# A change to a kernel

A Trainium2 kernel in raw Bass. Each change is traced through the code before it is run; then its result is given, and at the end why.

## The inputs

From the reference program:

~~~python
D_MODEL = 1024
BATCH = 1
SEQ = 1024
DEPTH = 1
DEC_BATCH = 8
DEC_SEQ = 8
PAST_LEN = 1024
PAGE_SIZE = 128
D_CONV = D_MODEL // 2
CONV_WIDTH = 3
N_HEADS = 8
HEAD_DIM = 64
D_ATT = N_HEADS * HEAD_DIM
D_FF = 4 * D_MODEL
Q_BLOCK = 128
RMS_EPS = 1e-6
SB_BIAS_INIT = -8.0
SPLIT_POINTS = (D_CONV, 2 * D_CONV, 3 * D_CONV,
                3 * D_CONV + D_ATT, 3 * D_CONV + 2 * D_ATT, 3 * D_CONV + 3 * D_ATT,
                3 * D_CONV + 3 * D_ATT + D_MODEL)
D_IN = 3 * D_CONV + 3 * D_ATT + 2 * D_MODEL
kernel_name = "hybrid_shortconv_stickbreaking_step"
_drawn_inputs = setup_inputs
def setup_inputs(seed: int = 0) -> dict:
    key = jax.random.key(seed)
    ks = jax.random.split(key, 20)
    n_pages = PAST_LEN // PAGE_SIZE
    n_used = DEC_BATCH * n_pages
    n_pool = n_used + n_used // 4
    f32 = jnp.float32
    x_prompt = jax.random.normal(ks[0], (BATCH, SEQ, D_MODEL), f32)
    x_sample = jax.random.normal(ks[1], (DEC_BATCH, DEC_SEQ, D_MODEL), f32)
    cache_k = jax.random.normal(ks[2], (DEPTH, n_pool, PAGE_SIZE, N_HEADS, HEAD_DIM), f32)
    cache_v = jax.random.normal(ks[3], (DEPTH, n_pool, PAGE_SIZE, N_HEADS, HEAD_DIM), f32)
    state_conv = jax.random.normal(ks[4], (DEPTH, DEC_BATCH, CONV_WIDTH - 1, D_CONV), f32)
    page_table = jax.random.permutation(ks[5], n_pool)[:n_used].astype(jnp.int32).reshape(DEC_BATCH, n_pages)
    norm1_w = 1.0 + 0.02 * jax.random.normal(ks[6], (DEPTH, D_MODEL), f32)
    w_in = jax.random.normal(ks[7], (DEPTH, D_MODEL, D_IN), f32) * D_MODEL ** -0.5
    conv_w = jax.random.normal(ks[8], (DEPTH, CONV_WIDTH, D_CONV), f32) * CONV_WIDTH ** -0.5
    w_proj_conv = jax.random.normal(ks[9], (DEPTH, D_CONV, D_MODEL), f32) * D_CONV ** -0.5
    w_proj_attn = jax.random.normal(ks[10], (DEPTH, D_ATT, D_MODEL), f32) * D_ATT ** -0.5
    att_bias = SB_BIAS_INIT + 0.1 * jax.random.normal(ks[16], (DEPTH, N_HEADS), f32)
    w_out = jax.random.normal(ks[11], (DEPTH, D_MODEL, D_MODEL), f32) * D_MODEL ** -0.5
    norm2_w = 1.0 + 0.02 * jax.random.normal(ks[12], (DEPTH, D_MODEL), f32)
    w_up = jax.random.normal(ks[13], (DEPTH, D_MODEL, D_FF), f32) * D_MODEL ** -0.5
    w_down = jax.random.normal(ks[14], (DEPTH, D_FF, D_MODEL), f32) * D_FF ** -0.5
    norm_f_w = 1.0 + 0.02 * jax.random.normal(ks[15], (D_MODEL,), f32)
    return {"x_prompt": x_prompt, "x_sample": x_sample, "cache_k": cache_k, "cache_v": cache_v,
            "state_conv": state_conv, "page_table": page_table, "norm1_w": norm1_w, "w_in": w_in,
            "conv_w": conv_w, "w_proj_conv": w_proj_conv, "w_proj_attn": w_proj_attn,
            "att_bias": att_bias, "w_out": w_out,
            "norm2_w": norm2_w, "w_up": w_up, "w_down": w_down, "norm_f_w": norm_f_w}
def setup_inputs(seed=0):
    import zlib
    import numpy as np
    out = dict(_drawn_inputs(seed))
    spreads = {}
    factors = {'cache_k': 5.94,
     'cache_v': 4.694,
     'w_proj_attn': 4.687,
     'att_bias': 8.0,
     'norm2_w': 3.39,
     'norm_f_w': 2.846}
    for name, (base, spread) in spreads.items():
        noise = np.random.default_rng([zlib.crc32(name.encode()), seed]).standard_normal(out[name].shape)
        drawn = base * np.exp(spread * noise) if base else spread * noise
        out[name] = __import__('jax').numpy.asarray(drawn.astype(out[name].dtype))
    for name, factor in factors.items():
        out[name] = (out[name] * factor).astype(out[name].dtype)
    return out
~~~

## The kernel

This version passes the check below. Parts that the changes do not touch are left out, as marked.

~~~python
from contextlib import ExitStack
import concourse.bass as bass
from concourse import mybir
F32 = mybir.dt.float32
F32R = mybir.dt.float32r
I32 = mybir.dt.int32
ALU = mybir.AluOpType
ACT = mybir.ActivationFunctionType
P = 128
EPS = 1e-6
Z_MAX = 40.0
MASKED = -1e30
Q, K, V, C, U, B = range(6)
GRAN = 4
N_CONST = 6
N_EARLY, N_STEPS = 5, 79
CONV_STEPS = 7
def ds(start, size):
    return bass.ds(start, size)
def hybrid_layer(nc, x_prompt, x_sample, cache_k, cache_v, state_conv, page_table, norm1_w, w_in, conv_w,
                 w_proj_conv, w_proj_attn, att_bias, w_out, norm2_w, w_up, w_down, norm_f_w,
                 y_prompt, y_sample, k_prompt, v_prompt, conv_prompt, k_sample, v_sample, conv_sample):
    _, SEQ, D = x_prompt.shape
    NSEQ, NEW, _ = x_sample.shape
    _, N_POOL, PAGE, NH, HD = cache_k.shape
    N_PAGES = page_table.shape[1]
    DC = state_conv.shape[3]
    D_FF = w_up.shape[2]
    SMP = NSEQ * NEW
    NTOK = SEQ + SMP
    KT = D // P
    NB = SEQ // P
    NPAIR = NH * HD // P
    PAST = N_PAGES * PAGE
    KEYS = PAST + SMP
    NQ = D_FF // D
    NITER = NSEQ // 2
    assert PAGE == P and 2 * HD == P and DC == NPAIR * P and NB == 8 and PAST == 8 * P and 2 * NEW * NSEQ == P
    CH = [(0, 364), (364, 728), (728, NTOK)]
    COL = {Q: 3 * DC, K: 3 * DC + D // 2, V: 3 * DC + D, C: DC, U: 2 * DC, B: 0}
    COL_GC, COL_GA = 3 * DC + 3 * NH * HD, 3 * DC + 3 * NH * HD + D
# ... lines 42 to 52 left out
    def rows(w):
        return w.rearrange("o (k p) n -> p (o k) n", p=P)
    win, wpc, wpa, wo, wup, wdn = map(rows, (w_in, w_proj_conv, w_proj_attn, w_out, w_up, w_down))
    ctx = ExitStack()
    with ctx:
        cursor = [(nc.sbuf_base + 31) // 32 * 32]
        def place(name, shape, dt, at=None):
            size = 4
            for n in shape[1:]:
                size *= n
            off = cursor[0] if at is None else at
            if at is None:
                cursor[0] += (size + 31) // 32 * 32
            return nc.alloc_sbuf_tensor_at(name, shape, dt, offset=off)
        ident = place("ident", [P, P], F32)
        identr = place("identr", [P, P], F32R)
# ... lines 69 to 82 left out
        WIDE = KT * NTOK
# ... lines 84 to 97 left out
        CW = 364
        sgc, sga = place("sgc", [P, NTOK], F32), place("sga", [P, NTOK], F32)
        ssq = place("ssq", [P, NTOK], F32, r4)
        sqt = place("sqt", [P, CW], F32, r4 + 4 * NTOK)
        CWB = -(-4 * CW // 32) * 32
        XIN = r4 + 4 * NTOK + CWB
        xin = place("xin", [P, (NB + 1) * P], F32, XIN)
        tt = [place(f"tt{s}", [P, CW], F32, r4 + s * CWB) for s in range(2)]
        ts_ = [place(f"ts{s}", [P, CW], F32, r4 + (2 + s) * CWB) for s in range(2)]
        rms = place("rms", [P, NTOK], F32, r4 + 4 * CWB)
        assert max(XIN + 4 * (NB + 1) * P, r4 + 4 * CWB + 4 * NTOK) <= nc.sbuf_usable_end
        NY = 3
        yst = [place(f"yst{s}", [P, D], F32, r1 + s * 4 * D) for s in range(NY)]
        sqf = place("sqf", [P, D], F32, r1 + NY * 4 * D)
        wfb = place("wfb", [P, D], F32, r2)
        cursor[0] = r2
        qs = place("qs", [P, NPAIR * SMP], F32)
        ks = place("ks", [P, NPAIR * SMP], F32)
        vs = place("vs", [SMP, NPAIR * P], F32)
        scratch = cursor[0]
        qh, ql = place("qh", [P, SEQ], F32R), place("ql", [P, SEQ], F32R)
        kh, kl = place("kh", [P, NTOK], F32R), place("kl", [P, NTOK], F32R)
        vhl = place("vhl", [P, NB * 2 * P], F32R)
        NV = 2 + SEQ + NSEQ * (2 + NEW)
        vcu = place("vcu", [P, NV], F32)
        NZ, NT = 4, 4
        zc = [place(f"zc{s}", [P, SEQ], F32) for s in range(NZ)]
        sp = [place(f"sp{s}", [P, SEQ], F32) for s in range(2)]
        th = [place(f"th{s}", [P, 512], F32R) for s in range(NT)]
        tl = [place(f"tl{s}", [P, 512], F32R) for s in range(NT)]
        stage = [place(f"stage{s}", [P, GRAN * P], F32) for s in range(2)]
        otmp = place("otmp", [P, 2 * P], F32)
        assert cursor[0] <= nc.sbuf_usable_end, cursor[0] - nc.sbuf_usable_end
        cursor[0] = scratch
        cache = [place(f"cache{s}", [P, GRAN * NPAIR * P], F32) for s in range(4)]
        ROWS = NPAIR * 2 * NEW
        NWIN = 2 * NPAIR
        WIN = P + 2 * NEW
        qblk = place("qblk", [P, NWIN * WIN], F32)
        kct = [place(f"kct{s}", [P, NPAIR * 512], F32) for s in range(2)]
        zs_c = place("zs_c", [P, KEYS], F32)
        sp_s = place("sp_s", [P, KEYS], F32)
        swT = place("swT", [P, (N_PAGES + 1) * P], F32)
        so = [place(f"so{s}", [ROWS, NPAIR * P], F32) for s in range(2)]
# ... lines 142 to 146 left out
        def f32(t):
            return t.bitcast(F32)
        def blocks(t, n=P):
            return t.rearrange("p (k n) -> p k n", n=n)
        ps = ctx.enter_context(nc.psum_tensor("ps", [P, 8 * 512], F32))
        X_BANK = [2 + 2 * (b % 3) for b in range(NB + 1)]
        def bank(b, a=0, e=512):
            return ps[:, b * 512 + a:b * 512 + e]
        ZB, TURN, AVB = 3, 5, 7
        credits = []
        def sem(name, credit=0):
            s = ctx.enter_context(nc.semaphore(name))
            if credit:
                credits.append((s, credit))
            return s
# ... lines 162 to 173 left out
        dense_free = sem("dense_free", 3)
        evac_hi = sem("evac_hi")
# ... lines 176 to 217 left out
        UNITS = 2 * NB
        UNIT = [(h, t) for top in range(NB - 1, 0, -2) for h in range(2) for t in (top, top - 1)]
        def width(u):
            return (UNIT[u][1] + 1) * P
        def groups(u):
            n = width(u) // P
            return [(a, min(a + GRAN, n)) for a in range(0, n, GRAN)]
        order = []
        dense = iter([(k, c) for k in range(6) for c in range(3)])
        def dense_step():
            order.append(("dense", *next(dense)))
        def unit_slot(n):
            def has(u):
                return 0 <= u < UNITS
            if has(n + 1):
                order.append(("logits", n + 1))
            if has(n):
                order.append(("softplus", n))
            if has(n - 1):
                order.append(("suffix", n - 1))
            if has(n - 3):
                order.extend(("low", n - 3, j) for j in range(len(groups(n - 3))))
            if has(n + 1):
                order.append(("cap", n + 1))
            if has(n - 1):
                order.append(("weights", n - 1))
            if has(n - 4):
                order.append(("out", n - 4))
            if taps:
                order.append(taps.pop(0))
            dense_half(n)
            if has(n - 2):
                order.extend(("turn", n - 2, j) for j in range(len(groups(n - 2))))
            if has(n - 3):
                order.extend(("av", n - 3, j) for j in range(len(groups(n - 3))))
        FIRST, LAST = 2, UNITS + 3
        N_LATE = 8
        late, taps = [], []
        def work(n):
            return 2 * P + sum(width(u) for u in (n + 1, n - 1, n - 2, n - 3) if 0 <= u < UNITS)
        total = sum(work(n) for n in range(FIRST, LAST + 1))
        def dense_half(n):
            seen = sum(work(m) for m in range(FIRST, n + 1))
            while n >= FIRST and len(late) < 2 * N_LATE and seen * 2 * N_LATE >= (len(late) + 1) * total * 0.84:
                half = len(late) % 2
                chunk = next(dense) if half == 0 else late[-1][1:]
                late.append((("first_half", "second_half")[half], *chunk))
                if late[-1] == ("first_half", B, 1):
                    order.extend(taps)
                    taps.clear()
                order.append(late[-1])
                if late[-1] == ("first_half", B, 0):
                    taps.extend(("conv", w) for w in range(3))
        for _ in range(7):
            dense_step()
        order.append(("k_out", 0))
        unit_slot(-1)
        dense_step()
        order += [("k_out", 1), ("k_out", 2)]
        unit_slot(0)
        dense_step()
        unit_slot(1)
        dense_step()
        order += [("v_out", j) for j in range(3)]
        for n in range(2, LAST + 1):
            unit_slot(n)
        assert next(dense, None) is None
        TURNS = [e for e in order if e[0] in ("k_out", "v_out", "turn")]
        turn_no = {e: n for n, e in enumerate(TURNS)}
        N_TURN = len(TURNS)
        W_TURNS = [e for e in order if e[0] == "turn"]
        w_no = {e: n for n, e in enumerate(W_TURNS)}
        N_W = len(W_TURNS)
        assert N_TURN % 2 == 0 and N_W % NT == 0 and UNITS % NZ == 0
        N_DENSE = 18
        P1_DENSE = NPAIR * N_DENSE
        S_TURNS = 4 * GRAN + 3 + 2
        K_TURNS = 4 * GRAN
        BY_DVE = [t < 4 or t % 2 == 1 for t in range(4 * GRAN)]
        DVE_PAGES = sum(BY_DVE)
        ACT_PAGES = 4 * GRAN - DVE_PAGES
        def kct_copied(eng, j, t):
            if BY_DVE[t]:
                eng.wait_ge(kct_dve, j * DVE_PAGES + sum(BY_DVE[:t + 1]) + 2)
            else:
                eng.wait_ge(kct_act, j * ACT_PAGES + t + 1 - sum(BY_DVE[:t + 1]) + 2)
        def key_use(j):
            return 0 if isinstance(j, int) and j == 0 else j * 2 - 1
        def value_use(j, last):
            return 2 * NITER - 1 if last else j * 2 + 2
        def newest_keys(j, last):
            return j if last else j + 1
        def out_use(j):
            return 0 if isinstance(j, int) and j == 0 else j - 1
        def turns_before(j):
            return 0 if isinstance(j, int) and j == 0 else S_TURNS - K_TURNS
        def s_weights_turned(j, last):
            return j * S_TURNS + (K_TURNS if last else 2 * K_TURNS)
# ... lines 316 to 328 left out
        def apart(eng):
            eng.sem_inc(passed, 1)
        def p1a_done(eng):
            eng.wait_ge(o_made, NPAIR * NB + 1)
            eng.wait_ge(dense_free, P1_DENSE + 3)
            eng.wait_ge(turned_used, NPAIR * N_W + NT)
            for s in range(2):
                eng.wait_ge(stage_out[s], 48 * NPAIR + 1)
            eng.wait_ge(cu_out, 16 * (1 + NSEQ) * NPAIR + 1)
        block = ctx.enter_context(nc.Block())
        @block.sync
        def _(sp_):
            def weight_tile(t, slot, views, wait):
                sp_.wait_ge(w_split, wait)
                apart(sp_)
                dst = blocks(raw[slot])
                for half, view in enumerate(views):
                    sp_.dma_start(dst[:, half * 4:half * 4 + 4, :], view).then_inc(raw_in[slot], 16)
            def halves(w, k0, col):
                return [w[:, k0 + 4 * s:k0 + 4 * s + 4, ds(col, P)] for s in range(2)]
# ... lines 349 to 352 left out
            def store_rows(i, tile, j):
                s = (3 * (tile == V) + j) % 2
                sp_.wait_ge(stage_made, i * 6 + 3 * (tile == V) + j + 1)
                apart(sp_)
                prompt, sample = kv_out[tile]
                if j < 2:
                    sp_.dma_start(prompt[:, j * GRAN:(j + 1) * GRAN, ds(i * P, P)], blocks(stage[s])).then_inc(stage_out[s], 16)
                else:
                    sp_.dma_start(sample[:, ds(i * P, P)], stage[s][0:SMP, 0:P]).then_inc(stage_out[s], 16)
            with sp_.Fori(0, NPAIR) as i:
                for k in (Q, K):
                    weight_tile(None, k % 2, halves(win, 0, i * P + COL[k]), i * 6 + k + 1)
                for e in order:
# ... lines 366 to 370 left out
                    if e[0] == "v_out":
                        store_rows(i, V, e[1])
                        if e[1] == 2:
                            sp_.wait_ge(turn_full, i * N_TURN + turn_no[("v_out", 2)] + 1)
                            apart(sp_)
                            with nc.allow_non_contiguous_dma(reason="two columns per sequence"):
                                for b in range(NSEQ):
                                    a = 2 + SEQ + b * (2 + NEW)
                                    sp_.dma_start(vcu[:, a:a + 2].rearrange("p (o w) -> p o w", o=1),
                                                  st[ds(i * P, P), b:b + 1, :]).then_inc(state_in, 16)
                sp_.wait_ge(dense_free, i * N_DENSE + 3 * U + 3 + 3)
                apart(sp_)
                with nc.allow_non_contiguous_dma(reason="two rows per sequence"):
# ... lines 384 to 394 left out
            def page_groups(j, src, use, first=False):
                for g in range(4):
                    if first and g == 2:
                        p1a_done(sp_)
                    sp_.wait_ge(page_used, use * 4 + g + 1)
                    apart(sp_)
                    numbers = [sp_.value_load(pages[0:1, ds(j * (2 * N_PAGES) + g * GRAN + n, 1)]) for n in range(GRAN)]
                    for n, page in enumerate(numbers):
                        sp_.dma_start(cache[g][:, n * NPAIR * P:(n + 1) * NPAIR * P].rearrange("p (o n) -> p o n", o=1),
                                      src[ds(page, 1), :, :].rearrange("o p n -> p o n")).then_inc(page_in[g], 16)
# ... lines 405 to 455 left out
            def step(ins):
                steps[0] += 1
                ins.then_inc(const_step, 1)
                pool.wait_ge(const_step, steps[0])
# ... lines 460 to 467 left out
            def split(t2, s, used):
                pool.wait_ge(raw_in[s], t2 * 32 + 32)
                if used is not None:
                    pool.wait_ge(*used)
                apart(pool)
                g.tensor_copy(wh[s][:, :], raw[s][:, :]).then_inc(w_hi, 1)
                return s
            def split_lo(s, t):
                pool.wait_ge(w_hi, t + 1)
                apart(pool)
                g.tensor_tensor(wl[s][:, :], raw[s][:, :], f32(wh[s][:, :]), ALU.subtract).then_inc(w_split, 1)
# ... lines 479 to 505 left out
            def p2_tile(j, n, used):
                split(j * 3 + (T0 + n // 2), n % 2, used)
                split_lo(n % 2, j * 6 + (2 * T0 + n))
            def p2_rest(j):
                p2_tile(j, 2, (gate_done, j * 12 + 3))
                p2_tile(j, 3, (gate_done, j * 12 + 6))
                p2_tile(j, 4, (proj_done, j * 6 + 3))
                p2_tile(j, 5, (gate_done, j * 12 + 9))
# ... lines 514 to 528 left out
        def _(pe):
            mm, tr = nc.tensor.matmul, nc.tensor.transpose
            def product(out, w, lo_w, ks, mov_h, mov_l, cols, first=True, last=True):
                n = len(ks)
                for a, k in enumerate(ks):
                    x = slice(k * NTOK + cols[0], k * NTOK + cols[1])
                    for m, (lhs, rhs) in enumerate(((w, mov_h), (w, mov_l), (lo_w, mov_h))):
                        ins = mm(out, lhs[:, k * P:(k + 1) * P], rhs[:, x], start=(first and a == 0 and m == 0),
                                 stop=(last and a == n - 1 and m == 2))
                return ins
            def width_of(c):
                return CH[c][1] - CH[c][0]
# ... lines 541 to 551 left out
            def p1a(i):
                def turn_bank(e):
                    n = turn_no[e]
                    last = TURNS[n - 2]
                    if n < 2 or last[0] == "turn":
                        pe.wait_ge(tl_made, i * N_W + (n if n < 2 else w_no[last] + 1 + 1) + 1)
                    else:
                        pe.wait_ge(stage_made, i * 6 + 3 * (last[0] == "v_out") + last[1] + 1)
                    return TURN + n % 2
                for e in order:
                    if e[0] == "dense":
                        _, k, c = e
                        d = 3 * k + c
                        pe.wait_ge(w_split, i * 6 + k + 1 + 2)
                        pe.wait_ge(dense_free, i * N_DENSE + d + 1)
                        if k == Q:
                            pe.wait_ge(xl_done, -(-CH[c][1] // P))
                        product(bank(c, 0, width_of(c)), wh[k % 2], wl[k % 2], range(KT), xh, xl, CH[c]).then_inc(dense_done, 1)
                    elif e[0] == "first_half":
                        _, k, c = e
                        pe.wait_ge(w_split, i * 6 + k + 1 + 2)
                        pe.wait_ge(dense_free, i * N_DENSE + 3 * k + c + 1)
                        product(bank(c, 0, width_of(c)), wh[k % 2], wl[k % 2], range(KT // 2), xh, xl, CH[c], last=False)
                    elif e[0] == "second_half":
                        _, k, c = e
                        product(bank(c, 0, width_of(c)), wh[k % 2], wl[k % 2], range(KT // 2, KT), xh, xl, CH[c],
                                first=False).then_inc(dense_done, 1)
                    elif e[0] == "k_out":
                        tb = turn_bank(e) * 512
                        pe.wait_ge(dense_free, i * N_DENSE + 3 * K + 3 + 3)
                        for b in range(GRAN * e[1], min(GRAN * e[1] + GRAN, NB + 1)):
                            n = P if b < NB else SMP
                            out = ps[0:n, tb + (b % GRAN) * P:tb + (b % GRAN) * P + P]
                            mm(out, kh[:, b * P:b * P + n], identr[:, :], start=True, stop=False)
                            ins = mm(out, kl[:, b * P:b * P + n], identr[:, :], start=False, stop=True)
                        ins.then_inc(turn_full, 1)
                    elif e[0] == "v_out":
                        tb = turn_bank(e) * 512
                        pe.wait_ge(dense_free, i * N_DENSE + 3 * V + 3 + 3)
                        apart(pe)
                        for b in range(GRAN * e[1], min(GRAN * e[1] + GRAN, NB + 1)):
                            n = P if b < NB else SMP
                            ins = tr(ps[0:n, tb + (b % GRAN) * P:tb + (b % GRAN) * P + P], vcu[:, b * P:b * P + n], ident[:, :])
                        ins.then_inc(turn_full, 1)
                    elif e[0] == "logits":
                        u = e[1]
                        h, t = UNIT[u]
                        r = slice(h * HD, h * HD + HD)
                        pe.wait_ge(zc_ready, i * UNITS + u + 1)
                        if u == 0:
                            pe.wait_ge(dense_free, i * N_DENSE + 3 * K + 3 + 3)
                        for a in range(0, width(u), 512):
                            z = min(width(u), a + 512)
                            for m, (x, y) in enumerate(((qh, kh), (qh, kl), (ql, kh))):
                                ins = mm(ps[:, ZB * 512 + a:ZB * 512 + z], x[r, t * P:(t + 1) * P], y[r, a:z],
                                         start=(m == 0), stop=(m == 2))
                        ins.then_inc(z_full, 1)
                    elif e[0] == "turn":
                        u, (a, z) = e[1], groups(e[1])[e[2]]
                        tb = turn_bank(e)
                        if e[2] == 0:
                            pe.wait_ge(w_made, i * UNITS + u + 1)
                        for j in range(a, z):
                            ins = tr(bank(tb, (j - a) * P, (j - a + 1) * P), zc[u % NZ][:, j * P:(j + 1) * P], ident[:, :])
                        ins.then_inc(turn_full, 1)
                    elif e[0] == "av":
                        u, (a, z) = e[1], groups(e[1])[e[2]]
                        h, t = UNIT[u]
                        key = ("turn", u, e[2])
                        s = w_no[key] % NT
                        if e[2] == 0 and u % 2 == 0:
                            pe.wait_ge(o_made, i * NB + u // 2 + 1)
                        pe.wait_ge(tl_made, i * N_W + w_no[key] + 1 + 2)
                        if u == 0:
# ... lines 626 to 676 left out
            def values(j, last):
                def turn_weights(t):
                    if t < 2:
                        kct_copied(pe, newest_keys(j, last), 4 * GRAN - 2 + t)
                    else:
                        pe.wait_ge(swt_made, j * 3 + 1)
                    apart(pe)
                    for b in range(GRAN * t, min(GRAN * (t + 1), N_PAGES + 1)):
                        m = P if b < N_PAGES else SMP
                        ins = tr(ps[0:m, (TURN + t % 2) * 512 + (b % GRAN) * P:(TURN + t % 2) * 512 + (b % GRAN) * P + P],
                                 zs_c[:, b * P:b * P + m], ident[:, :])
                    ins.then_inc(s_turned, 1)
                def page_sums(n, half):
                    g = 2 * n + half
                    if n == 0:
                        pe.wait_ge(swt_made, j * 3 + half + 1)
                    pe.wait_ge(page_in[g], value_use(j, last) * 64 + 64)
                    for a in range(GRAN):
                        at = (half * GRAN + a) * P + n * ROWS
                        ins = mm(ps[0:ROWS, n * 512:(n + 1) * 512], swT[:, at:at + ROWS],
                                 cache[g][:, a * NPAIR * P:(a + 1) * NPAIR * P], start=(half == 0 and a == 0), stop=False)
                    ins.then_inc(page_used, 1)
                def new_sum(n):
                    if n == 0:
                        pe.wait_ge(swt_made, j * 3 + 3)
                        apart(pe)
                    at = N_PAGES * P + n * ROWS
                    mm(ps[0:ROWS, n * 512:(n + 1) * 512], swT[0:SMP, at:at + ROWS], vs[:, :], start=False, stop=True).then_inc(so_full, 1)
                def turn_outputs(n):
                    pe.wait_ge(so_copied, j * 2 + n + 1)
                    apart(pe)
                    for p in range(NPAIR):
                        ins = tr(bank(TURN + n, p * ROWS, (p + 1) * ROWS), so[n][:, p * P:(p + 1) * P], ident[0:ROWS, 0:ROWS])
                    ins.then_inc(s_turned, 1)
# ... lines 711 to 751 left out
            def plain_tile(slot, tile_no, first_step, mov_h, mov_l, ready=None):
                pe.wait_ge(w_split, tile_no)
                for c in range(3):
                    pe.wait_ge(step_free, first_step + c + 1)
                    if ready is not None:
                        pe.wait_ge(ready[0], ready[1] + c)
                    product(bank(3 * slot + c, 0, width_of(c)), wh[slot], wl[slot], range(KT), mov_h, mov_l, CH[c]).then_inc(step_done, 1)
            with pe.Fori(0, KT // 2) as j:
                for h in range(2):
                    def turn_x(g):
                        n = 3 * h + g
                        pe.wait_ge(xt_free, j * 6 + n + 1)
                        apart(pe)
                        for b in range(GRAN * g, min(GRAN * g + GRAN, NB + 1)):
                            m = P if b < NB else SMP
                            ins = tr(bank(6 + n % 2, (b % GRAN) * P, (b % GRAN) * P + m), xin[0:m, b * P:(b + 1) * P], ident[0:m, 0:m])
                        ins.then_inc(xt_turned, 1)
# ... lines 769 to 781 left out
            for c in range(3):
# ... lines 783 to 785 left out
                if c == 2:
                    pe.wait_ge(rms_root, 1)
                mm(bank(6 + c % 2, 0, width_of(c)), ones[:, :], ssq[:, CH[c][0]:CH[c][1]], start=True, stop=True).then_inc(rms_sum, 1)
            base += KT
            with pe.Fori(0, NQ) as g:
# ... lines 791 to 809 left out
        def _(act):
            A = nc.scalar.activation
# ... lines 812 to 819 left out
            def root(b):
                n, r = (P if b < NB else SMP), stat[b]
                act.wait_ge(x_in[b // 2], 16)
                if b == 0:
                    act.wait_ge(const_step, N_EARLY)
                else:
                    act.wait_ge(x_squared, b)
                A(sq0[0:n, :], xr[0:n, b * D:(b + 1) * D], ACT.Square, accum_out=r[0:n, 0:1]).then_inc(x_squared, 1)
                act.wait_ge(x_squared, b + 1)
                A(r[0:n, 1:2], r[0:n, 0:1], ACT.Sqrt, scale=1.0 / D, bias=eps[0:n, 0:1]).then_inc(x_root, 1)
            root(0)
            root(1)
            for b in range(NB + 1):
                if b + 2 <= NB:
                    root(b + 2)
                n, at = (P if b < NB else SMP), X_BANK[b] * 512
                act.wait_ge(x_turned, b + 1)
                A(blocks(xh, NTOK)[:, :, b * P:b * P + n], blocks(ps[:, at:at + D])[:, :, 0:n], ACT.Copy).then_inc(xh_done, 1)
            act.wait_ge(xl_done, NB + 1)
            act.wait_ge(consts_in, 16 * N_CONST)
            def evac(i, d):
                k, (a, z) = d // 3, CH[d % 3]
                if k == Q:
                    z = min(z, SEQ)
                if k in (Q, K):
                    act.wait_ge(dense_done, i * N_DENSE + d + 1)
                    A((qh, kh)[k][:, a:z], bank(d % 3, 0, z - a), ACT.Copy, scale=HD ** -0.5 if k == Q else 1.0).then_inc(evac_hi, 1)
            def p1a(i):
                for e in order:
                    if e[0] in ("dense", "first_half"):
                        if 3 * e[1] + e[2] > 0:
                            evac(i, 3 * e[1] + e[2] - 1)
                    elif e[0] in ("k_out", "v_out"):
                        m = 3 * (e[0] == "v_out") + e[1]
                        s = m % 2
                        act.wait_ge(turn_full, i * N_TURN + turn_no[e] + 1)
                        act.wait_ge(stage_out[s], i * 48 + 16 * (m // 2) + 1)
                        if m >= 5:
                            act.wait_ge(v_made, i * 3 + m - 4)
                        n, w = (P, 512) if e[1] < 2 else (SMP, P)
                        tb = (TURN + turn_no[e] % 2) * 512
                        A(stage[s][0:n, 0:w], ps[0:n, tb:tb + w], ACT.Copy).then_inc(stage_made, 1)
                    elif e[0] == "softplus":
                        u = e[1]
                        act.wait_ge(zc_ready, i * UNITS + u + 1 + 1)
                        A(sp[u % 2][:, 0:width(u)], zc[u % NZ][:, 0:width(u)], ACT.Exp).then_inc(exp_done, 1)
                        act.wait_ge(exp_done, i * UNITS + u + 1)
                        A(sp[u % 2][:, 0:width(u)], sp[u % 2][:, 0:width(u)], ACT.Ln, bias=1.0).then_inc(sp_made, 1)
                    elif e[0] == "weights":
                        u = e[1]
                        act.wait_ge(arg_made, i * UNITS + u + 1)
                        A(zc[u % NZ][:, 0:width(u)], zc[u % NZ][:, 0:width(u)], ACT.Exp).then_inc(w_made, 1)
                    elif e[0] == "turn":
                        u, (a, z) = e[1], groups(e[1])[e[2]]
                        act.wait_ge(turn_full, i * N_TURN + turn_no[e] + 1)
                        act.wait_ge(turned_used, i * N_W + w_no[e] + 1)
                        A(th[w_no[e] % NT][:, 0:(z - a) * P], bank(TURN + turn_no[e] % 2, 0, (z - a) * P), ACT.Copy).then_inc(th_made, 1)
                    elif e[0] == "out":
                        u = e[1]
                        h, t = UNIT[u]
                        if u % 2 == 1:
                            act.wait_ge(turned_used, i * N_W + w_no[("turn", u, len(groups(u)) - 1)] + 1 + NT)
                            act.wait_ge(o_made, i * NB + u // 2 + 1)
                            r, o = slice(h * HD, h * HD + HD), slice(HD - h * HD, 2 * HD - h * HD)
                            A(otmp[r, :], ps[o, AVB * 512:AVB * 512 + 2 * P], ACT.Copy).then_inc(otmp_made, 1)
            act.preload_act_table_set("natural_log_exp_and_others")
            with act.Fori(0, NPAIR) as i:
                p1a(i)
            def keys(j, between=()):
                copy_keys(act, j, between, False, kct_act, lambda out, in_: A(out, in_, ACT.Copy))
            def softplus(j):
                act.wait_ge(s_zc, j + 1 + 1)
                A(sp_s[:, :], zs_c[:, :], ACT.Exp).then_inc(s_exp, 1)
                act.wait_ge(s_exp, j + 1)
                A(sp_s[:, :], sp_s[:, :], ACT.Ln, bias=1.0).then_inc(s_sp, 1)
            def weights(j):
                act.wait_ge(s_arg, j + 1)
                A(zs_c[:, :], zs_c[:, :], ACT.Exp).then_inc(s_w, 1)
            def values(j, last):
                for t in range(3):
                    n = P if t < 2 else SMP
                    w = 512 if t < 2 else P
                    act.wait_ge(s_turned, s_weights_turned(j, last) + t + 1)
                    A(swT[0:n, t * 512:t * 512 + w], ps[0:n, (TURN + t % 2) * 512:(TURN + t % 2) * 512 + w], ACT.Copy).then_inc(swt_made, 1)
                for n in range(2):
                    act.wait_ge(so_full, j * 2 + n + 1)
                    A(so[n][:, :], ps[0:ROWS, n * 512:(n + 1) * 512], ACT.Copy).then_inc(so_copied, 1)
            p1a_done(act)
            keys(0)
# ... lines 909 to 915 left out
            for k in range(KT):
                A(bh[:, k * NTOK:(k + 1) * NTOK], br[:, k * NTOK:(k + 1) * NTOK], ACT.Copy).then_inc(b_hi, 1)
            with act.Fori(0, KT // 2) as j:
                for h in range(2):
# ... lines 920 to 926 left out
            for c in range(3):
                (a, z) = CH[c]
                act.wait_ge(m_made, 3 * KT - 3 + c + 1 + 3)
                for k in (slice(0, KT // 2), slice(KT // 2, KT)):
                    A(blocks(mh, NTOK)[:, k, a:z], blocks(mg, NTOK)[:, k, a:z], ACT.Copy).then_inc(m_hi, 1)
            act.wait_ge(m_lo, 6)
            with act.Fori(0, KT // 2) as j:
                for h in range(2):
                    f = j * 2 + h
                    for g in range(3):
# ... lines 937 to 939 left out
                        apart(act)
                        A(x1[:, ds(f * NTOK + g * 512, w)], bank(6 + n % 2, 0, w), ACT.Copy).then_inc(xt_free, 1)
                    for c in range(3):
                        n, (a, z) = 3 * h + c, CH[c]
                        act.wait_ge(step_free, j * 6 + n + 1 + 6)
                        apart(act)
                        A(yh[:, ds(f * NTOK + a, z - a)], x1[:, ds(f * NTOK + a, z - a)], ACT.Copy, scale=w2c[:, ds(f, 1)]).then_inc(y_hi, 1)
                        act.wait_ge(ssq_made, j * 6 + n + 1)
                        apart(act)
                        A(sqt[:, 0:z - a], x1[:, ds(f * NTOK + a, z - a)], ACT.Square).then_inc(sq_made, 1)
            for c in range(3):
                a, z = CH[c]
                act.wait_ge(rms_sum, c + 1)
                if c == 0:
                    act.wait_ge(xt_turned, 3 * KT)
                A(rms[:, a:z], bank(6 + c % 2, 0, z - a), ACT.Sqrt, scale=1.0 / D, bias=eps[:, 0:1]).then_inc(rms_root, 1)
            with act.Fori(0, NQ) as g:
                with act.Fori(0, KT // 2) as j:
                    for n in range(6):
# ... lines 959 to 963 left out
                        apart(act)
                        A(hh[:, ds((j * 2 + n // 3) * NTOK + a, z - a)], ts_[s][:, 0:z - a], ACT.Copy).then_inc(h_hi, 1)
            act.preload_act_table_set("sqrt_and_others")
            for b in range(NB + 1):
                n, r = (P if b < NB else SMP), stat[b]
                act.wait_ge(f_turned, b + 1)
                if b >= 1:
                    act.wait_ge(f_squared, b)
                A(sqf[0:n, :], ps[0:n, (b % 4) * 1024:(b % 4) * 1024 + D], ACT.Square, accum_out=r[0:n, 0:1]).then_inc(f_squared, 1)
                act.wait_ge(f_squared, b + 1)
                A(r[0:n, 1:2], r[0:n, 0:1], ACT.Sqrt, scale=1.0 / D, bias=eps[0:n, 0:1]).then_inc(f_root, 1)
        @block.vector
        def _(v):
            V_ = nc.vector
            v.wait_ge(const_step, N_EARLY)
            V_.tensor_copy(identr[:, :], ident[:, :]).then_inc(identr_made, 1)
            def scale_rows(b):
                n, r = (P if b < NB else SMP), stat[b]
                v.wait_ge(x_root, b + 1)
                V_.reciprocal(r[0:n, 2:3], r[0:n, 1:2]).then_inc(x_rec, 1)
                v.wait_ge(x_rec, b + 1)
                V_.scalar_tensor_tensor(out=xr[0:n, b * D:(b + 1) * D], in0=xr[0:n, b * D:(b + 1) * D], scalar=r[0:n, 2:3],
                                        in1=w1b[0:n, :], op0=ALU.mult, op1=ALU.mult).then_inc(x_scaled, 1)
            v.wait_ge(w1_in, 16)
            scale_rows(0)
            for b in range(NB + 1):
                if b < NB:
                    scale_rows(b + 1)
                n, at = (P if b < NB else SMP), X_BANK[b] * 512
                v.wait_ge(xh_done, b + 1)
                V_.tensor_tensor(blocks(xl, NTOK)[:, :, b * P:b * P + n], blocks(ps[:, at:at + D])[:, :, 0:n],
                                 f32(blocks(xh, NTOK)[:, :, b * P:b * P + n]), ALU.subtract).then_inc(xl_done, 1)
            v.wait_ge(consts_in, 16 * N_CONST)
            SB = 2 + SEQ
            def evac(i, d):
                k, c = d // 3, d % 3
                a, z = CH[c]
                src = bank(c, 0, z - a)
                v.wait_ge(dense_done, i * N_DENSE + d + 1)
                at = i * NTOK
                if k == Q:
                    e = min(z, SEQ)
                    v.wait_ge(evac_hi, i * 6 + d + 1)
                    if c == 2:
                        V_.tensor_scalar(qs[:, ds(i * SMP, SMP)], bank(c, e - a, z - a), HD ** -0.5, None, ALU.mult).then_inc(qs_made, 1)
                    V_.scalar_tensor_tensor(out=ql[:, a:e], in0=bank(c, 0, e - a), scalar=HD ** -0.5, in1=f32(qh[:, a:e]),
                                            op0=ALU.mult, op1=ALU.subtract).then_inc(dense_free, 1)
                elif k == K:
                    v.wait_ge(evac_hi, i * 6 + d + 1)
                    if c == 2:
                        V_.tensor_copy(ks[:, ds(i * SMP, SMP)], bank(c, SEQ - a, z - a)).then_inc(ks_made, 1)
                    V_.tensor_tensor(kl[:, a:z], src, f32(kh[:, a:z]), ALU.subtract).then_inc(dense_free, 1)
                elif k == V:
                    if c == 0:
                        v.wait_ge(cu_out, i * (16 * (1 + NSEQ)) + 1)
                    V_.tensor_copy(vcu[:, a:z], src).then_inc(dense_free, 1)
                elif k == C:
                    V_.tensor_copy(br[:, ds(at + a, z - a)], src).then_inc(dense_free, 1)
                elif k == U:
                    if c == 0:
                        v.wait_ge(turn_full, i * N_TURN + turn_no[("v_out", 2)] + 1)
                        V_.memset(vcu[:, 0:2], 0.0).then_inc(pad_made, 1)
                    e = min(z, SEQ)
                    v.wait_ge(dense_free, i * N_DENSE + 3 * C + 3 + 3)
                    ins = V_.tensor_tensor(vcu[:, 2 + a:2 + e], ps[:, c * 512:c * 512 + e - a], br[:, ds(at + a, e - a)], ALU.mult)
                    if c == 2:
                        ins.then_inc(conv_step, 1)
                        x = c * 512 + e - a
                        ins = V_.tensor_tensor(vcu[:, SB:NV].rearrange("p (b x) -> p b x", x=2 + NEW)[:, :, 2:2 + NEW],
                                               ps[:, x:x + SMP].rearrange("p (b t) -> p b t", t=NEW),
                                               br[:, ds(at + SEQ, SMP)].rearrange("p (b t) -> p b t", t=NEW), ALU.mult)
                    ins.then_inc(dense_free, 1)
                elif k == B:
                    if c == 0:
                        v.wait_ge(conv_step, i * CONV_STEPS + CONV_STEPS)
                    V_.tensor_tensor(br[:, ds(at + a, z - a)], src, br[:, ds(at + a, z - a)], ALU.mult).then_inc(dense_free, 1)
            def conv(i, w):
                if w == 0:
                    v.wait_ge(dense_free, i * N_DENSE + 3 * U + 3 + 3)
                    v.wait_ge(state_in, i * (16 * NSEQ) + 16 * NSEQ)
                    v.wait_ge(pad_made, i + 1)
# ... lines 1045 to 1055 left out
            def p1a(i):
                for e in order:
                    if e[0] in ("dense", "first_half"):
                        if 3 * e[1] + e[2] > 0:
                            evac(i, 3 * e[1] + e[2] - 1)
                    elif e[0] == "conv":
                        conv(i, e[1])
                    elif e[0] == "cap":
                        u = e[1]
                        W, h = width(u), UNIT[u][0]
                        v.wait_ge(z_full, i * UNITS + u + 1)
                        bias = bias_p[:, ds(i * 2 + h, 1)]
                        if W > P:
                            V_.tensor_scalar(zc[u % NZ][:, 0:W - P], ps[:, ZB * 512:ZB * 512 + W - P], bias, Z_MAX, ALU.add, ALU.min)
                        V_.scalar_tensor_tensor(out=zc[u % NZ][:, W - P:W], in0=ps[:, ZB * 512 + W - P:ZB * 512 + W], scalar=bias,
                                                in1=diag_cap[:, :], op0=ALU.add, op1=ALU.min).then_inc(zc_ready, 1)
                    elif e[0] == "suffix":
                        u = e[1]
                        W = width(u)
                        rev = sp[u % 2][:, 0:W][:, ::-1]
                        v.wait_ge(sp_made, i * UNITS + u + 1)
                        V_.tensor_tensor_scan(rev, rev, rev, 0.0, ALU.add, ALU.bypass).then_inc(suffix_made, 1)
                        v.wait_ge(suffix_made, i * UNITS + u + 1)
                        V_.tensor_tensor(zc[u % NZ][:, 0:W], zc[u % NZ][:, 0:W], sp[u % 2][:, 0:W], ALU.subtract).then_inc(arg_made, 1)
                    elif e[0] == "low":
                        e = ("turn", *e[1:])
                        (a, z), s = groups(e[1])[e[2]], w_no[e] % NT
                        w = (z - a) * P
                        v.wait_ge(th_made, i * N_W + w_no[e] + 1)
                        V_.tensor_tensor(tl[s][:, 0:w], bank(TURN + turn_no[e] % 2, 0, w), f32(th[s][:, 0:w]), ALU.subtract).then_inc(tl_made, 1)
                    elif e[0] == "v_out":
                        m = 3 + e[1]
                        s = m % 2
                        v.wait_ge(stage_made, i * 6 + m + 1)
                        if e[1] < 2:
                            src = stage[s][:, :].rearrange("p (b h d) -> p b h d", h=2, d=HD)
                            dst = vhl[:, e[1] * GRAN * 2 * P:(e[1] + 1) * GRAN * 2 * P].rearrange("p (b h x d) -> p b h x d", h=2, x=2, d=HD)
                            for h in range(2):
                                V_.tensor_copy(dst[:, :, h, h, :], src[:, :, h, :]).then_inc(vh_made, 1)
                            v.wait_ge(vh_made, i * 4 + 2 * e[1] + 2)
                            V_.tensor_tensor(dst[:, :, 0, 1, :], src[:, :, 0, :], f32(dst[:, :, 0, 0, :]), ALU.subtract)
                            V_.tensor_tensor(dst[:, :, 1, 0, :], src[:, :, 1, :], f32(dst[:, :, 1, 1, :]), ALU.subtract).then_inc(v_made, 1)
                        else:
                            V_.tensor_copy(vs[:, ds(i * P, P)], stage[s][0:SMP, 0:P]).then_inc(v_made, 1)
                    elif e[0] == "out":
                        u = e[1]
                        h, t = UNIT[u]
                        if u % 2 == 1:
                            r = slice(h * HD, h * HD + HD)
                            v.wait_ge(otmp_made, i * NB + u // 2 + 1)
                            V_.tensor_tensor(br[r, ds(i * NTOK + (4 * NTOK + t // 2 * (2 * P)), 2 * P)], ps[r, AVB * 512:AVB * 512 + 2 * P],
                                             otmp[r, :], ALU.add).then_inc(o_made, 1)
                evac(i, N_DENSE - 1)
            with v.Fori(0, NPAIR) as i:
                p1a(i)
            def own_q(j):
                for n in range(2):
                    for h in range(2):
                        r = slice(h * HD, h * HD + HD)
                        dst = qblk[r, n * NPAIR * WIN:(n + 1) * NPAIR * WIN].rearrange("p (w x) -> p w x", x=WIN)[:, :, h * NEW:h * NEW + NEW]
                        src = qs[r, :].rearrange("p (w x) -> p w x", x=SMP)[:, :, ds(j * (2 * NEW) + n * NEW, NEW)]
                        V_.tensor_copy(dst, src).then_inc(qblk_made, 1)
            def capped(j):
                v.wait_ge(new_z_full, j + 1)
                V_.scalar_tensor_tensor(out=zs_c[:, PAST:KEYS], in0=bank(AVB, 0, SMP), scalar=bias_s[:, 0:1],
                                        in1=new_cap[:, ds(j * SMP, SMP)], op0=ALU.add, op1=ALU.min).then_inc(new_z_read, 1)
                V_.tensor_scalar(zs_c[:, 0:PAST], ps[:, ZB * 512:ZB * 512 + PAST], bias_s[:, 0:1], Z_MAX,
                                 ALU.add, ALU.min).then_inc(s_zc, 1)
            def keys(j, between=()):
                copy_keys(v, j, between, True, kct_dve, lambda out, in_: V_.tensor_copy(out, in_))
            def suffix(j):
                rev = sp_s[:, :][:, ::-1]
                v.wait_ge(s_sp, j + 1)
                V_.tensor_tensor_scan(rev, rev, rev, 0.0, ALU.add, ALU.bypass).then_inc(s_suffix, 1)
                v.wait_ge(s_suffix, j + 1)
                V_.tensor_tensor(zs_c[:, :], zs_c[:, :], sp_s[:, :], ALU.subtract).then_inc(s_arg, 1)
            def values(j, last):
                for n in range(2):
                    v.wait_ge(s_turned, s_weights_turned(j, last) + 3 + n + 1)
                    for h in range(2):
                        r = slice(h * HD, h * HD + HD)
                        step_ = ROWS + 2 * NEW
                        src = ps[r, (TURN + n) * 512:(TURN + n) * 512 + NPAIR * step_].rearrange("p (w x) -> p w x", x=step_)[:, :, h * NEW:h * NEW + NEW]
                        dst = blocks(br[r, :], NTOK)[:, NPAIR:2 * NPAIR, ds(j * (2 * NEW) + (SEQ + n * NEW), NEW)]
                        ins = V_.tensor_copy(dst, src)
                    ins.then_inc(so_made, 1)
# ... lines 1142 to 1205 left out
                    def low(n):
                        a, z = CH[n % 3]
                        y = ds((j * 2 + n // 3) * NTOK + a, z - a)
                        v.wait_ge(h_hi, g * (3 * KT) + j * 6 + n + 1)
                        V_.tensor_tensor(hl[:, y], ts_[n % 2][:, 0:z - a], f32(hh[:, y]), ALU.subtract).then_inc(h_lo, 1)
# ... lines 1211 to 1234 left out
INPUTS = ["x_prompt", "x_sample", "cache_k", "cache_v", "state_conv", "page_table", "norm1_w", "w_in", "conv_w",
          "w_proj_conv", "w_proj_attn", "att_bias", "w_out", "norm2_w", "w_up", "w_down", "norm_f_w"]
def kernel(**inputs):
# ... lines 1238 to 1248 left out
    for name in INPUTS:
        a = np.ascontiguousarray(inputs[name])
        arrays["in_" + name] = a
        args.append(nc.dram_tensor("in_" + name, a.shape, mybir.dt.from_np(a.dtype), kind="ExternalInput").ap())
    for name, shape in shapes:
        args.append(nc.dram_tensor("out_" + name, shape, F32, kind="ExternalOutput").ap())
# ... lines 1255 to 1258 left out
~~~

## The check

Each version is built for the chip and then run in the instruction-level simulator with its race detector on. The run must end, and the outputs must be finite and agree with the reference within bounds. A version can fail by a data race, a semaphore race, a deadlock, NaN or inf, wrong values, a read of memory that it has not written, or a refusal by the build. The simulator fills memory that was never written with NaN and refuses most reads of bytes that still belong to an earlier tile.

## Change 1, to the kernel above

~~~diff
--- before.py
+++ after.py
@@ -115,12 +115,13 @@
         ks = place("ks", [P, NPAIR * SMP], F32)
         vs = place("vs", [SMP, NPAIR * P], F32)
         scratch = cursor[0]
-        qh, ql = place("qh", [P, SEQ], F32R), place("ql", [P, SEQ], F32R)
-        kh, kl = place("kh", [P, NTOK], F32R), place("kl", [P, NTOK], F32R)
+        q2 = [place(f"q2_{h}", [P, SEQ], F32R) for h in range(2)]
+        kh2 = [place(f"kh2_{h}", [P, NTOK], F32R) for h in range(2)]
+        kl = place("kl", [P, NTOK], F32R)
         vhl = place("vhl", [P, NB * 2 * P], F32R)
         NV = 2 + SEQ + NSEQ * (2 + NEW)
         vcu = place("vcu", [P, NV], F32)
-        NZ, NT = 4, 4
+        NZ, NT = 4, 3
         zc = [place(f"zc{s}", [P, SEQ], F32) for s in range(NZ)]
         sp = [place(f"sp{s}", [P, SEQ], F32) for s in range(2)]
         th = [place(f"th{s}", [P, 512], F32R) for s in range(NT)]
@@ -582,7 +583,9 @@
                         for b in range(GRAN * e[1], min(GRAN * e[1] + GRAN, NB + 1)):
                             n = P if b < NB else SMP
                             out = ps[0:n, tb + (b % GRAN) * P:tb + (b % GRAN) * P + P]
-                            mm(out, kh[:, b * P:b * P + n], identr[:, :], start=True, stop=False)
+                            for h in range(2):
+                                r = slice(h * HD, h * HD + HD)
+                                mm(out, kh2[h][r, b * P:b * P + n], identr[r, :], start=(h == 0), stop=False)
                             ins = mm(out, kl[:, b * P:b * P + n], identr[:, :], start=False, stop=True)
                         ins.then_inc(turn_full, 1)
                     elif e[0] == "v_out":
@@ -602,9 +605,9 @@
                             pe.wait_ge(dense_free, i * N_DENSE + 3 * K + 3 + 3)
                         for a in range(0, width(u), 512):
                             z = min(width(u), a + 512)
-                            for m, (x, y) in enumerate(((qh, kh), (qh, kl), (ql, kh))):
-                                ins = mm(ps[:, ZB * 512 + a:ZB * 512 + z], x[r, t * P:(t + 1) * P], y[r, a:z],
-                                         start=(m == 0), stop=(m == 2))
+                            out, q = ps[:, ZB * 512 + a:ZB * 512 + z], slice(t * P, (t + 1) * P)
+                            mm(out, q2[h][:, q], kh2[h][:, a:z], start=True, stop=False)
+                            ins = mm(out, q2[h][r, q], kl[r, a:z], start=False, stop=True)
                         ins.then_inc(z_full, 1)
                     elif e[0] == "turn":
                         u, (a, z) = e[1], groups(e[1])[e[2]]
@@ -843,7 +846,15 @@
                     z = min(z, SEQ)
                 if k in (Q, K):
                     act.wait_ge(dense_done, i * N_DENSE + d + 1)
-                    A((qh, kh)[k][:, a:z], bank(d % 3, 0, z - a), ACT.Copy, scale=HD ** -0.5 if k == Q else 1.0).then_inc(evac_hi, 1)
+                    for h in range(2):
+                        r, o = slice(h * HD, h * HD + HD), slice(HD - h * HD, 2 * HD - h * HD)
+                        src = bank(d % 3, 0, z - a)[r, :]
+                        if k == Q:
+                            ins = A(q2[h][r, a:z], src, ACT.Copy, scale=HD ** -0.5)
+                        else:
+                            A(kh2[h][o, a:z], src, ACT.Copy)
+                            ins = A(kh2[h][r, a:z], src, ACT.Copy)
+                    ins.then_inc(evac_hi, 1)
             def p1a(i):
                 for e in order:
                     if e[0] in ("dense", "first_half"):
@@ -1006,13 +1017,19 @@
                     v.wait_ge(evac_hi, i * 6 + d + 1)
                     if c == 2:
                         V_.tensor_scalar(qs[:, ds(i * SMP, SMP)], bank(c, e - a, z - a), HD ** -0.5, None, ALU.mult).then_inc(qs_made, 1)
-                    V_.scalar_tensor_tensor(out=ql[:, a:e], in0=bank(c, 0, e - a), scalar=HD ** -0.5, in1=f32(qh[:, a:e]),
-                                            op0=ALU.mult, op1=ALU.subtract).then_inc(dense_free, 1)
+                    for h in range(2):
+                        r, o = slice(h * HD, h * HD + HD), slice(HD - h * HD, 2 * HD - h * HD)
+                        ins = V_.scalar_tensor_tensor(out=q2[h][o, a:e], in0=bank(c, 0, e - a)[r, :], scalar=HD ** -0.5,
+                                                      in1=f32(q2[h][r, a:e]), op0=ALU.mult, op1=ALU.subtract)
+                    ins.then_inc(dense_free, 1)
                 elif k == K:
                     v.wait_ge(evac_hi, i * 6 + d + 1)
                     if c == 2:
                         V_.tensor_copy(ks[:, ds(i * SMP, SMP)], bank(c, SEQ - a, z - a)).then_inc(ks_made, 1)
-                    V_.tensor_tensor(kl[:, a:z], src, f32(kh[:, a:z]), ALU.subtract).then_inc(dense_free, 1)
+                    for h in range(2):
+                        r = slice(h * HD, h * HD + HD)
+                        ins = V_.tensor_tensor(kl[r, a:z], src[r, :], f32(kh2[h][r, a:z]), ALU.subtract)
+                    ins.then_inc(dense_free, 1)
                 elif k == V:
                     if c == 0:
                         v.wait_ge(cu_out, i * (16 * (1 + NSEQ)) + 1)
~~~

### Trace

1. Hunks in order.
   - Placement: `qh`/`ql` become `q2[0..1]`, `kh` becomes `kh2[0..1]`, `kl` stays, and `NT` goes from 4 to 3, so `th` and `tl` lose a slot each.
   - PE `k_out`: the `kh` identity product becomes two 64-row products into a TURN bank.
   - PE `logits`: three 64-row products become one 128-row and one 64-row product in banks 3 and 4.
   - ScalarE `evac`: one copy becomes two (Q) or four (K), with `evac_hi` on the last.
   - VectorE `evac`, Q and K: one subtraction becomes two half-partition ones, with `dense_free` on the second.

2. Space. Before, `qh, ql, kh, kl` take 4096+4096+4352+4352 = 16896 bytes. After, `q2` is 8192, `kh2` is 8704 and `kl` is 4352, or 21248. That adds 4352, and dropping `th3` and `tl3` returns 4096. Net growth is 256 bytes. The phase layout from `scratch` is now 21248 + 8192 (`vhl`) + 4448 (`vcu`, 4424 padded) + 16384 + 8192 + 12288 + 4096 + 1024 = 75872. The base `r2` is in left-out lines, so the total cannot be formed. The trade of one `NT` slot for one `kh` copy suggests that the space was counted, but this remains a small open risk.

3. Divisibility. For each head, t = 7..4 has two groups and t = 3..0 has one, giving 12. Two heads give `N_W = 24`. 24 % 3 == 0, and `N_TURN` = 24+6 = 30 is even. Both asserts hold.

4. Does `NT = 3` make a deadlock? In slot n, PE issues `turn(n-2,0)`, `turn(n-2,1)`, `av(n-3,0)`, `av(n-3,1)`. Let the turns be w and w+1, so the products are w-2 and w-1. ScalarE waits `turned_used, i * N_W + w_no[e] + 1`. With NT credits, turn w needs product w-3, from the previous slot. Turn w+1 needs product w-2, which PE issues after turn w+1.
   PE must therefore reach w-2 without that `th` copy. Its `turn_bank` for turn w+1 waits for `tl_made` of an entry two turns back, served by `low(n-3)` early in VectorE's slot n. The product w-2 waits `tl_made` of w-2, served likewise. For even u it waits `o_made`, which comes from `out(n-4)`. ScalarE and VectorE both issue that before the turns of slot n. No wait leads back to the blocked copy, so the cycle does not close.

5. Wrap of the slots. In trip 1, turn 0 waits for 24+1 = 25. Taking 3 credits gives 22 products, 0..21, and slot 0 was last used by w = 21. In the middle, w = 12 waits 13, so products 0..9 are done, and slot 0 was last used by 9. The last, w = 23, waits 24, so products 0..20 are done, and slot 2 was last used by 20. The creation of `turned_used` is in left-out lines. The printed `NPAIR * N_W + NT` and `+ 1 + NT` are written for a credit that follows `NT`. The waits meet on that reading.

6. Contents of the operands. ScalarE writes `q2[h][r]` with scaled high parts. VectorE writes `q2[h][o]` from `bank(...)[r, :]` minus `f32(q2[h][r, a:e])`, the low part of the same head. ScalarE fills both `kh2[h][o]` and `kh2[h][r]` from PSUM rows r. For h = 1, r = 64:128 and o = 0:64. The full product gives qhi·khi + qlo·khi over 128 rows. The 64-row product with `kl[r, a:z]` gives qhi·klo. These are the former three terms, only regrouped, and the `start`/`stop` flags open and end one group per bank.

7. Coverage before the first read. K chunks 0:364, 364:728 and 728:1088 fill all columns of both `kh2` tiles in both halves. Q's last chunk is cut at 1024, and logits read at most 1024 columns. The unit 0 wait on `dense_free` for K's last chunk covers Q as well, since VectorE evacuates Q first. No unwritten half remains.

8. Do the unmarked ScalarE copies have an ordering edge? `evac_hi` fires from `kh2[1][r]` or `q2[1][r]`. The Trainium skill's PSUM page makes the ScalarE queue strict FIFO and engine-attached updates fire on completion. The earlier copies precede that instruction in the queue. VectorE waits `evac_hi, i * 6 + d + 1`, still one increment per chunk, then signals `dense_free` to PE. VectorE's pairs signal on the second in the same way. The counts stay at 6 and 18 a trip.
   The bank is also safe: VectorE begins to read only after ScalarE's final copy.

9. Reuse across trips. Next-trip writes to `q2` and `kh2` follow `dense_done` of that trip's matmul. The matmul stands behind all earlier logits and `k_out` on PE, where matmuls start and complete in program order. VectorE's reads of `kh2[h][r]` precede the `dense_free` that PE takes before later dense work. No overwrite race is found.

10. Operand legality. The new VectorE operation has one PSUM input, one SBUF input and an immediate; both inputs start at r, so the two-SBUF-input quadrant hazard does not arise. The output begins at 0 or 64, an offset from its inputs. ScalarE already makes the same kind of 64-row move in `otmp[r, :]` from `ps[o, ...]`. VectorE has no printed precedent for it, and the Trainium skill does not say it is refused.

11. `k_out` arithmetic. h = 0 multiplies by `identr[0:64, :]`, fills columns 0..63 and gives zeros elsewhere; `start=True` clears the bank's bits. h = 1 adds rows 64..127 into columns 64..127. The `kl` product then adds the low parts. For b = 0, 3 and 8 the value is khi + klo, with `n = 64` at b = 8. Each block begins its own group after the preceding block has ended, so clearing the bits does no harm.

12. Can the two 64-row products collide? They use row tiles 0 and 64, back to back, with one output bank and no wait between them. The Trainium skill's PSUM page warns that different row tiles of one tiling mode writing one bank × quadrant raise `PSUM_COLLISION`, and that software must order them. This is a real hazard of the new code on silicon. In an instruction-level simulation, both writes come from one engine queue in program order and the sums come out right. Whether the race detector models concurrent row tiles is not shown. In `logits`, the 128-row product and the 64-row one share rows, so they are not two disjoint tiles of one mode.

13. Weighing. Values, counts, slot reuse and deadlock all close. Two open points remain: the row-tile pair in `k_out`, which would appear as a bank conflict if the detector treats it as one, and the 256 bytes of extra SBUF. The riskiest new access that closes is the read of `kh2[h][:, a:z]`, written in both halves by ScalarE and closed by `ins.then_inc(evac_hi, 1)` with VectorE's wait and `dense_free`. The forecast is a pass, with a PSUM bank conflict as the likeliest alternative.

Verdict before the run: it passes the check (chance of passing: 70 in 100).

### Result

The version failed with a data race.

~~~text
PsumBankConflict: PSUM bank conflict (core 0): PE WRITE(ps) and the earlier PE WRITE(ps) both use PSUM bank 5, partitions 0-31, and nothing orders them: the earlier instruction is PE instruction #241 and engine PE is only synchronized with PE instructions through #216. PSUM collision: two Tensor Engine matmuls from different row tiles (stationary operands at SBUF partitions 0 and 64, tiling mode 64x128) write the same PSUM bank quadrant (partitions 0-127 and 0-127) without ordering. The PE array runs different row tiles of one tiling mode concurrently; on trn2 this is NRT error 1004 (PSUM_COLLISION) at 4 or more fp32 columns per matmul and silently wrong sums at 1-2 columns.
Prior Instruction I-2104 :  PE Matmult wait:S[dense_free]>=R[PE_tmp_2101] out=[dt.float32@ps_set+2560:[[4096, 128], [1, 128]]] in=[dt.float32r@identr_50_set:[[128, 64], [1, 128]], dt.float32r@kh2_0_100_set:[[1088, 64], [1, 128]]] start_tensor_calc=True stop_tensor_calc=False tile_size=(64, 128) tile_position=(0, 0) 
Current Instruction I-2105 :  PE Matmult out=[dt.float32@ps_set+2560:[[4096, 128], [1, 128]]] in=[dt.float32r@identr_50_set+8192:[[128, 64], [1, 128]], dt.float32r@kh2_1_101_set+69632:[[1088, 64], [1, 128]]] start_tensor_calc=False stop_tensor_calc=False tile_size=(64, 128) tile_position=(64, 0) 
~~~

## Trying a fix

Step 12 found it: in `k_out`, I-2104 and I-2105 are the `kh2[0]` and `kh2[1]` products at tile rows 0 and 64 (mode 64x128), both writing bank 5, which is `TURN`. Selecting each head by `identr` columns keeps 128 rows in every product.

~~~diff
--- before.py
+++ after.py
@@ -586,5 +586,5 @@
                             for h in range(2):
                                 r = slice(h * HD, h * HD + HD)
-                                mm(out, kh2[h][r, b * P:b * P + n], identr[r, :], start=(h == 0), stop=False)
+                                mm(out[:, r], kh2[h][:, b * P:b * P + n], identr[:, r], start=(h == 0), stop=False)
                             ins = mm(out, kl[:, b * P:b * P + n], identr[:, :], start=False, stop=True)
                         ins.then_inc(turn_full, 1)
~~~

All three `k_out` products now use one 128-row tile, so queue order suffices. Both halves of `kh2` are written, and the zeros of `identr` remove the duplicate half. The first `start` clears the bank's bits; head 1 therefore overwrites its own 64 columns, and `kl` adds to both halves. No count or space changes. Risks are the sliced output group and the untested `logits` mix of 128 and 64 rows, which the first fault may hide. Chance of passing: 80 in 100.

The patched version passed the check.

The run confirms that the detector accepts the `k_out` products and that the outputs agree; the patched version was not run on a chip. The patch cures the fault without adding a wait: no two `k_out` products use different row tiles. The regrouped `logits`, with 128-row and 64-row products in one bank, also passed, so the check finds no second fault there. No other printed place needs the mend.

## Why change 1 failed

PE queue order does not make two row tiles of one tiling mode safe in one bank quadrant; the message and the PSUM page of the Trainium skill both give this rule. Before the change, the high part was one product over all 128 rows, so `k_out` held no pair of row tiles.

A chip would be harmed: the skill measures error 1004 at 4 or more fp32 columns, and each of these matmuls writes 128.

The trace in hindsight. Step 12 reached the exact pair and the exact rule, then discounted it with "both writes come from one engine queue in program order and the sums come out right". The page it cites says that software must order such writes, and that the error is raised on hardware. The result shows that the detector models row tiles and that the conflict counts as a data race.

Step 11 checked only the arithmetic and the clearing of bits. Step 9 used "matmuls start and complete in program order" for the reuse of `q2` and `kh2` in SBUF, where it holds; the same sentence does not license writes from two row tiles to one bank. Step 13 then ranked a hazard certain in the code as a mere alternative to a pass. The byte sum of step 2 and the turn counts of step 3 recount correctly, and step 12's remark that the two `logits` products share rows agrees with the patched version's pass.

To carry over. When a matmul is split along its contraction rows into pieces that start at different partitions, check whether the pieces write the same PSUM bank and quadrant with no wait between them. PE program order does not order different row tiles of one tiling mode.
